# A change to a kernel

A Trainium2 kernel in raw Bass. Each change is traced through the code before it is run; then its result is given, and at the end why.

## The inputs

From the reference program:

~~~python
D_MODEL = 1024
BATCH = 1
SEQ = 512
DEPTH = 1
CHUNK = 64
N_BACK = 8
BAND = (N_BACK + 1) * CHUNK
N_HEADS = 8
HEAD_DIM = 64
ATTN_WIDTH = N_HEADS * HEAD_DIM
REL_CLIP = 256
SG_BLOCK = 128
SG_GROUPS = 4
SG_WIDTH = 512
SG_GROUP_DIM = SG_WIDTH // SG_GROUPS
IN_WIDTH = 3 * ATTN_WIDTH + 2 * SG_WIDTH + 2 * D_MODEL
N_EXPERTS = 32
TOP_K = 4
D_FF = D_MODEL
SWIGLU_LIMIT = 7.0
SWIGLU_ALPHA = 1.702
MOE_BLOCK = 128
EPS = 1e-6
kernel_name = "chunked_attn_gmlp_gated_moe_block"
_drawn_inputs = setup_inputs
def setup_inputs(seed: int = 0) -> dict:
    key = jax.random.key(seed)
    ks = jax.random.split(key, 24)
    f32 = jnp.float32
    def nrm(k, shape, scale):
        return jax.random.normal(k, shape, f32) * scale
    return {
        "x": nrm(ks[0], (BATCH, SEQ, D_MODEL), 1.0),
        "norm1_g": 1.0 + nrm(ks[1], (DEPTH, D_MODEL), 0.02),
        "w_in": nrm(ks[2], (DEPTH, D_MODEL, IN_WIDTH), D_MODEL ** -0.5),
        "q_norm_g": 1.0 + nrm(ks[3], (DEPTH, HEAD_DIM), 0.02),
        "k_norm_g": 1.0 + nrm(ks[4], (DEPTH, HEAD_DIM), 0.02),
        "rel_bias": nrm(ks[5], (DEPTH, N_HEADS, 2 * REL_CLIP + 1), 0.5),
        "sg_ln_g": 1.0 + nrm(ks[6], (DEPTH, SG_WIDTH), 0.02),
        "sg_ln_b": nrm(ks[7], (DEPTH, SG_WIDTH), 0.02),
        "sg_w": nrm(ks[8], (DEPTH, SG_GROUPS, SG_BLOCK, SG_BLOCK), SG_BLOCK ** -0.5),
        "sg_b": 1.0 + nrm(ks[9], (DEPTH, SG_GROUPS, SG_BLOCK), 0.02),
        "w_branch_a": nrm(ks[10], (DEPTH, ATTN_WIDTH, D_MODEL), ATTN_WIDTH ** -0.5),
        "w_branch_b": nrm(ks[11], (DEPTH, SG_WIDTH, D_MODEL), SG_WIDTH ** -0.5),
        "w_out": nrm(ks[12], (DEPTH, D_MODEL, D_MODEL), D_MODEL ** -0.5),
        "norm2_g": 1.0 + nrm(ks[13], (DEPTH, D_MODEL), 0.02),
        "router_w": nrm(ks[14], (DEPTH, D_MODEL, N_EXPERTS), D_MODEL ** -0.5),
        "router_b": nrm(ks[15], (DEPTH, N_EXPERTS), 0.01),
        "w_gate_up": nrm(ks[16], (DEPTH, N_EXPERTS, D_MODEL, 2 * D_FF), D_MODEL ** -0.5),
        "b_gate_up": nrm(ks[17], (DEPTH, N_EXPERTS, 2 * D_FF), 0.01),
        "w_down": nrm(ks[18], (DEPTH, N_EXPERTS, D_FF, D_MODEL), D_FF ** -0.5),
        "b_down": nrm(ks[19], (DEPTH, N_EXPERTS, D_MODEL), 0.01),
    }
def setup_inputs(seed=0):
    import zlib
    import numpy as np
    out = dict(_drawn_inputs(seed))
    spreads = {}
    factors = {'q_norm_g': 3.838,
     'k_norm_g': 4.602,
     'sg_ln_g': 2.678,
     'sg_ln_b': 8.988,
     'sg_b': 2.817,
     'b_gate_up': 8.0,
     'b_down': 8.0,
     'router_b': 3.766}
    for name, (base, spread) in spreads.items():
        noise = np.random.default_rng([zlib.crc32(name.encode()), seed]).standard_normal(out[name].shape)
        drawn = base * np.exp(spread * noise) if base else spread * noise
        out[name] = jnp.asarray(drawn.astype(out[name].dtype))
    for name, factor in factors.items():
        out[name] = (out[name] * factor).astype(out[name].dtype)
    return out
~~~

## The kernel

This version passes the check below. Parts that the changes do not touch are left out, as marked.

~~~python
from contextlib import ExitStack
import concourse.bass as bass
from concourse import mybir
ALU = mybir.AluOpType
ACT = mybir.ActivationFunctionType
AX_X = mybir.AxisListType.X
F32 = mybir.dt.float32
I32 = mybir.dt.int32
U32 = mybir.dt.uint32
P = 128
SLOTS = 12
CHUNK = 2048
REG = 2048
NEG = -1e30
def block_kernel(nc, x, norm1_g, w_in, q_norm_g, k_norm_g, rel_bias, sg_ln_g, sg_ln_b, sg_w, sg_b,
                 w_branch_a, w_branch_b, w_out, norm2_g, router_w, router_b,
                 w_gate_up, b_gate_up, w_down, b_down, out):
    _, S, D = x.shape
    H, REL = rel_bias.shape[1:]
    DH = q_norm_g.shape[1]
    G = sg_w.shape[1]
    SGW = sg_ln_g.shape[1]
    AW = H * DH
    E = router_w.shape[2]
    FF = w_down.shape[2]
    TOPK = 4
    CLIP = (REL - 1) // 2
    LIMIT, ALPHA, EPS = 7.0, 1.702, 1e-6
    T = S // P
# ... lines 30 to 36 stand in the diff
    UNITS = 8 + 4 + 8 + 8 + 4
    U_BASE, B_BASE, A_BASE, O_BASE = 8, 12, 20, 28
# ... lines 39 to 48 left out
    for kind, base, col in (("b", B_BASE, gb0), ("a", A_BASE, ga0)):
        for half in range(2):
# ... lines 51 to 73 left out
    h2_rows = nc.dram_tensor("h2_rows", (S, D), F32, kind="Internal").ap()
    rel_rows = nc.dram_tensor("rel_rows", (H, 5 * P), F32, kind="Internal").ap()
    gu_rows = w_gate_up.rearrange("l e k n -> (l e k) n")
    down_rows = w_down.rearrange("l e k n -> (l e k) n")
    out_rows = out.rearrange("b s d -> (b s) d")
    x_rows = x.rearrange("b s d -> (b s) d")
    with ExitStack() as ctx:
        def sb(name, shape, dt=F32):
            return ctx.enter_context(nc.sbuf_tensor(name, shape, dt))
        def sem(name):
            return ctx.enter_context(nc.semaphore(name))
        ring = sb("ring", [P, SLOTS, CHUNK])
        work = sb("work", [P, 13 * REG])
        def region(r, off, n):
            return work[:, r * REG + off:r * REG + off + n]
# ... lines 89 to 92 left out
        x2 = region(2, 0, 2 * REG).rearrange("p (t d) -> p t d", t=T)
# ... lines 94 to 98 left out
        relM = region(9, 0, 1024).rearrange("p (b n) -> p b n", b=2)
        srow = region(9, 1024, 1024).rearrange("p (b n) -> p b n", b=2)
# ... lines 101 to 107 stand in the diff
        ln_b = region(12, 512, 512)
# ... lines 109 to 118 left out
        TE = T * E
        logits, chosen, weight, hit, before, place_a = (
            rt[:, n * TE:(n + 1) * TE].rearrange("p (t e) -> p t e", t=T) for n in range(6))
# ... lines 122 to 134 left out
        col_code = rt[0:E, 1164:1165]
# ... lines 136 to 156 stand in the diff
        mean = sb("mean", [P, 8])
        smax = sb("smax", [P, 2])
        nmax = sb("nmax", [P, 2])
        ssum = sb("ssum", [P, 2])
        rsum = sb("rsum", [P, 2])
# ... lines 162 to 169 stand in the diff
        PJ = ctx.enter_context(nc.psum_tensor("PJ", [P, 2, 1024], F32))
        SBK = ctx.enter_context(nc.psum_tensor("SBK", [P, 2, 512], F32))
        TT = ctx.enter_context(nc.psum_tensor("TT", [P, 1024], F32))
        PT, PV = TT[:, 0:512], TT[:, 512:1024]
        YD = SBK[:, :, :].rearrange("p b n -> p (b n)")
        arrived = [sem(f"arrived{j}") for j in range(SLOTS)]
        x_in = [sem(f"x_in{t}") for t in range(T)]
        rows_in, bias_in, sgw_in, rel_in_s, ln_in = (sem(n) for n in
            ("rows_in", "bias_in", "sgw_in", "rel_in_s", "ln_in"))
        rel_stored, relM_in, x_again, late_in = (sem(n) for n in ("rel_stored", "relM_in", "x_again", "late_in"))
        pool_made = sem("pool_made")
# ... lines 181 to 183 left out
        bias_turned, bias_ready = sem("bias_turned"), sem("bias_ready")
# ... lines 185 to 199 left out
        x2_ready, x2_sq, x2_var, x2_std, h2_ready = (sem(n) for n in
            ("x2_ready", "x2_sq", "x2_var", "x2_std", "h2_ready"))
        h2_stored, out_stored = sem("h2_stored"), sem("out_stored")
        h2_turned, h2T_ready, logits_ready = sem("h2_turned"), sem("h2T_ready"), sem("logits_ready")
        top_ready, top_exp, chosen_ready, counted = (sem(n) for n in
            ("top_ready", "top_exp", "chosen_ready", "counted"))
        extra_cols, extra_base, extra_hot, extra_ready, routed = (sem(n) for n in
# ... lines 207 to 228 stand in the diff
            return eng.value_load(table[0:1, bass.ds(at, 1)], min_val=0, max_val=most)
        block = ctx.enter_context(nc.Block())
        @block.sync
        def _(sp):
            for t in range(T):
                sp.dma_start(xin[:, t, :], x_rows[t * P:(t + 1) * P, :]).then_inc(x_in[t], 16)
            for c, (kind, col, _) in enumerate(chunks):
                if c >= SLOTS:
                    sp.wait_ge(unit_ready, chunks[c - SLOTS][2])
                if kind == "in":
                    src, n = w_in[0, :, col:col + PAIRC], PAIRC
                elif kind == "o":
                    src, n = w_out[0, :, col:col + PAIRC], PAIRC
                else:
                    src, n = (w_branch_a if kind == "a" else w_branch_b)[0, :, col:col + 512], 512
                sp.dma_start(ring[:, slot(c), :].rearrange("p (k n) -> p k n", n=n),
# ... lines 245 to 251 stand in the diff
                if j < KD:
                    sp.dma_start(ring[:, j, :], gu_rows[bass.ds(e * D + j * P, P), :]).then_inc(arrived[j], 16)
# ... lines 254 to 257 left out
            for j in range(SLOTS):
                sp.wait_ge(unit_ready, chunks[DENSE - SLOTS + j][2])
                expert_chunk(0, j)
# ... lines 261 to 266 stand in the diff
                    used(i - 1, j)
                    expert_chunk(i, j)
            sp.wait_ge(routed, 1)
            n_extra = load(sp, NX_AT, EXTRA)
# ... lines 271 to 279 left out
        def _(pool):
            made = [0]
            def link(ins):
                made[0] += 1
                ins.then_inc(pool_made, 1)
                pool.wait_ge(pool_made, made[0])
# ... lines 286 to 298 left out
            nc.gpsimd.affine_select(out=sgw_rows, in_=sgw_rows, compare_op=ALU.is_ge, fill=0.0, base=0,
                                    pattern=[[0, G], [-1, P]], channel_multiplier=1).then_inc(sgw_masked, 1)
            pool.wait_ge(rel_stored, 16)
            pool.wait_ge(wT_ready, 1)
            for h in range(H):
                if h >= 2:
                    pool.wait_ge(smax_ready, T * (h - 1))
                src = bass.AP(rel_rows.tensor, h * 5 * P, [[1, P], [1, 4 * P]])
                pool.dma_start(relM[:, h % 2, :], src).then_inc(relM_in, 16)
# ... lines 308 to 348 stand in the diff
            with pool.Fori(1, E) as i:
                n, nn = load(pool, i + N_AT, S), load(pool, i + (N_AT + 1), S)
                gather(nn, i + 1)
                scatter(n, i)
# ... lines 353 to 374 stand in the diff
            def link(ins):
                made[0] += 1
                ins.then_inc(act_chain, 1)
                act.wait_ge(act_chain, made[0])
            act.dma_start(rows[0:KD, :], norm1_g.rearrange("l (k p) -> (l k) p", p=P)).then_inc(rows_in, 16)
            for r, g in ((KD, q_norm_g), (KD + 1, k_norm_g)):
                for half in range(2):
                    act.dma_start(rows[r:r + 1, half * DH:(half + 1) * DH], g[0:1, :]).then_inc(rows_in, 16)
            act.dma_start(sgw_rows, sg_w[0].rearrange("g t s -> t g s")).then_inc(sgw_in, 16)
# ... lines 384 to 391 stand in the diff
                if t:
# ... lines 393 to 396 left out
            link(nc.scalar.activation(rstd[:, 0:T], stat[:, 0:T], ACT.Sqrt, bias=eps[:, 0:1], scale=1.0 / D))
# ... lines 398 to 404 stand in the diff
            for u in range(4):
# ... lines 406 to 410 left out
                nc.scalar.activation(scratch, PJ[:, u % 2, :], ACT.Square).then_inc(qk_sq, 1)
# ... lines 412 to 477 left out
            nc.scalar.activation(rstd[:, 0:T], stat[:, 0:T], ACT.Sqrt, bias=eps[:, 0:1],
                                 scale=1.0 / D).then_inc(x2_std, 1)
            for t in range(T):
                act.wait_ge(h2_turned, t + 1)
                nc.scalar.activation(h2T[:, :, t * P:(t + 1) * P],
                                     PJ[:, t % 2, :].rearrange("p (k n) -> p k n", k=KD), ACT.Copy).then_inc(h2T_ready, 1)
            for t in range(T):
                act.wait_ge(top_ready, 1)
# ... lines 486 to 525 stand in the diff
        @block.vector
        def _(dve):
            made = [0]
            def link(ins):
                made[0] += 1
                ins.then_inc(dve_chain, 1)
                dve.wait_ge(dve_chain, made[0])
# ... lines 533 to 667 left out
                link(nc.vector.max_index(top_i[:, t, :], top[:, t, :], logits[:, t, :]))
# ... lines 669 to 675 stand in the diff
                if k == 0:
                    link(nc.vector.tensor_tensor(chosen, ie, idx, ALU.is_equal))
# ... lines 678 to 722 left out
            J = EXTRA + 1
            link(nc.vector.tensor_copy(table[0:1, XE_AT:XE_AT + J], SBK[0:1, 0, 16:16 + J]))
            link(nc.vector.tensor_copy(table[0:1, XB_AT:XB_AT + J], SBK[0:1, 0, 32:32 + J]))
# ... lines 726 to 806 stand in the diff
                    dve.nop()
        @block.tensor
        def _(pe):
            mm = nc.tensor.matmul
            def have(c):
                pe.wait_ge(arrived[slot(c)], 16 * uses(c))
            def wchunk(c, n):
                return ring[:, slot(c), :].rearrange("p (k n) -> p k n", n=n)
# ... lines 815 to 822 stand in the diff
            for g in range(G):
                last = nc.tensor.transpose(SBK[:, 1, g * P:(g + 1) * P], sgw_rows[:, g, :], ident[:])
            last.then_inc(sgw_turned, 1)
            for t in range(T):
# ... lines 827 to 829 left out
                for k in range(KD):
                    last = nc.tensor.transpose(PJ[:, t % 2, k * P:(k + 1) * P], xin[:, t, k * P:(k + 1) * P], ident[:])
# ... lines 832 to 979 left out
            J = EXTRA + 1
            for b in range(3):
                mm(SBK[0:1, 0, 16:16 + J], col_eb[:, 0:1], oh_x[:, b, :], start=(b == 0), stop=(b == 2))
            for b in range(3):
                for again in range(b + 1):
                    mm(SBK[0:1, 0, 32:32 + J], col_eb[:, 1:2], oh_x[:, b, :], start=(b == 0), stop=(b == 2 and again == b))
# ... lines 986 to 1076 stand in the diff
        'w_branch_a', 'w_branch_b', 'w_out', 'norm2_g', 'router_w', 'router_b',
        'w_gate_up', 'b_gate_up', 'w_down', 'b_down']
# ... lines 1079 to 1094 left out
~~~

## The check

Each version is built for the chip and then run in the instruction-level simulator with its race detector on. The run must end, and the outputs must be finite and agree with the reference within bounds. A version can fail by a data race, a semaphore race, a deadlock, NaN or inf, wrong values, a read of memory that it has not written, or a refusal by the build. The simulator fills memory that was never written with NaN and refuses most reads of bytes that still belong to an earlier tile.

## Change 1, to the kernel above

~~~diff
--- before.py
+++ after.py
@@ -30,7 +30,8 @@
     KD = D // P
     FT = FF // P
     HP = H // 2
-    SIZES = (64, 96, 128)
+    SIZES = {64: [(64, 0)], 96: [(64, 0), (32, 512)], 128: [(128, 0)]}
+    ROUNDS = {64: [(0, 0, 256), (0, 256, 256)], 96: [(0, 0, 512), (1, 0, 256)], 128: [(0, 0, 512), (0, 512, 512)]}
     EXTRA = S * TOPK // P - 1
     PAIRC = 256
     assert T == 4 and KD == 8 and FT == 8 and AW == 512 and SGW == 512 and DH == 64 and G == 4
@@ -101,7 +102,7 @@
         prow = region(10, 0, 1024).rearrange("p (b n) -> p b n", b=2)
         pcol = region(10, 1024, 1024).rearrange("p (b n) -> p b n", b=2)
         scratch = region(11, 0, 1024)
-        bias_rows = region(11, 1024, 768).rearrange("p (c n) -> p c n", c=6)
+        bias_rows = region(11, 1024, 512).rearrange("p (c n) -> p c n", c=4)
         gate = region(11, 0, 1024).rearrange("p (b n) -> p b n", b=2)
         gated = region(11, 1024, 512)
         ln_g = region(12, 0, 512)
@@ -136,21 +137,25 @@
         oh_x = rt[0:E, 1170:1170 + 3 * (EXTRA + 1)].rearrange("p (b j) -> p b j", b=3)
         xg = region(9, 0, 1024)
         yrow = region(9, 1024, 1024)
-        xT = region(10, 0, 1024).rearrange("p (k n) -> p k n", k=KD)
-        hh = region(10, 1024, 1024).rearrange("p (m n) -> p m n", m=FT)
-        eg = region(11, 0, 1024).rearrange("p (m n) -> p m n", m=FT)
-        eu = region(11, 1024, 1024).rearrange("p (m n) -> p m n", m=FT)
-        es = region(7, 0, 1024).rearrange("p (m n) -> p m n", m=FT)
-        iota_s = region(8, 0, 512)
-        onehot = region(8, 512, 512).rearrange("p (t n) -> p t n", t=T)
-        yT = region(8, 1024, 1024).rearrange("p (m n) -> p m n", m=KD)
+        xt = region(10, 0, 1024)
+        hh = region(10, 1024, 1024)
+        gs = region(11, 0, 1024)
+        us = region(11, 1024, 1024)
+        eg = region(7, 0, 1024)
+        eu = region(7, 1024, 1024)
+        es = region(6, 0, 1024)
+        slots_128 = region(8, 0, 512)
+        slots_64 = region(8, 512, P)
+        slots_32 = region(8, 640, P)
+        onehot = region(8, 1024, 1024).rearrange("p (b t n) -> p b t n", b=2, t=T)
+        wTe = region(6, 1024, 512)
+        bd_rows = region(1, 0, 1024)
         ident = sb("ident", [P, P])
         ones = sb("ones", [P, P])
         before_m = sb("before_m", [P, P])
         rows = sb("rows", [P, P])
         colT = sb("colT", [P, 10])
-        biasT = sb("biasT", [P, E * 2 * FT + E * KD])
-        bguT, bdT = biasT[:, 0:E * 2 * FT], biasT[:, E * 2 * FT:]
+        bguT = sb("bguT", [P, E * 2 * FT])
         eps = sb("eps", [P, 1])
         stat = sb("stat", [P, 16])
         rstd = sb("rstd", [P, 16])
@@ -162,8 +167,9 @@
         pos = sb("pos", [P, T, E + 1])
         vals = sb("vals", [P, T, E + 1, 2])
         val_e = sb("val_e", [P, T, 2])
-        plan_i = sb("plan_i", [P, 2], I32)
-        plan_w = sb("plan_w", [P, 2])
+        copy_no = sb("copy_no", [P, 2])
+        plan_i = sb("plan_i", [P, 4], I32)
+        plan_w = sb("plan_w", [P, 4])
         tokn = sb("tokn", [P, T])
         table = sb("table", [1, 80], I32)
         N_AT, XE_AT, XB_AT, NX_AT = 0, E + 1, E + 1 + EXTRA + 1, E + 1 + 2 * (EXTRA + 1)
@@ -207,22 +213,25 @@
             ("extra_cols", "extra_base", "extra_hot", "extra_ready", "routed"))
         hot_ready, plan_there, plan_ready = sem("hot_ready"), sem("plan_there"), sem("plan_ready")
         gathered, xg_turned, xT_ready = sem("gathered"), sem("xg_turned"), sem("xT_ready")
-        gu_ready, chunk_used, g_ready, s_ready, hh_ready = (sem(n) for n in
-            ("gu_ready", "chunk_used", "g_ready", "s_ready", "hh_ready"))
-        yd_ready, yT_ready, y_turned, y_ready, scattered = (sem(n) for n in
-            ("yd_ready", "yT_ready", "y_turned", "y_ready", "scattered"))
+        gu_ready, chunk_used, gs_ready, us_ready, turned, turned_read, g_ready, s_ready, hh_ready = (sem(n) for n in
+            ("gu_ready", "chunk_used", "gs_ready", "us_ready", "turned", "turned_read", "g_ready", "s_ready", "hh_ready"))
+        yd_ready, y_ready, scattered = (sem(n) for n in ("yd_ready", "y_ready", "scattered"))
+        weights_turned, wTe_ready, bd_in, bias_added, biased = (sem(n) for n in
+            ("weights_turned", "wTe_ready", "bd_in", "bias_added", "biased"))
         dve_chain, act_chain, pool_chain = sem("dve_chain"), sem("act_chain"), sem("pool_chain")
         def free_before(u):
             return u // 2
         def by_rows(eng, count, body):
-            with eng.If(count < SIZES[0] + 1):
-                body(SIZES[0])
+            with eng.If(count < 65):
+                body(64)
             with eng.Else():
-                with eng.If(count < SIZES[1] + 1):
-                    body(SIZES[1])
+                with eng.If(count < 97):
+                    body(96)
                 with eng.Else():
-                    body(SIZES[2])
+                    body(128)
                 eng.nop()
+        def folded(rows_, b):
+            return rows_.rearrange("s (j n) -> (s j) n", j=P // b)
         def settle(eng):
             eng.wait_ge(routed, 1)
         def load(eng, at, most):
@@ -245,7 +254,7 @@
                              src.rearrange("(k p) n -> p k n", p=P)).then_inc(arrived[slot(c)], 16)
             def used(i, j):
                 if j in (KD - 1, SLOTS - 1):
-                    sp.wait_ge(gu_ready if j < KD else yd_ready, i * 2 + 2)
+                    sp.wait_ge(gu_ready if j < KD else yd_ready, i + 1)
                 else:
                     sp.wait_ge(chunk_used, i * (SLOTS - 2) + (j + 1 if j < KD else j))
             def expert_chunk(e, j):
@@ -261,6 +270,8 @@
             for t in range(T):
                 sp.wait_ge(h2_ready, t + 1)
                 sp.dma_start(h2_rows[t * P:(t + 1) * P, :], h2[:, t, :]).then_inc(h2_stored, 16)
+            for t in range(T):
+                sp.wait_ge(biased, t + 1)
                 sp.dma_start(out_rows[t * P:(t + 1) * P, :], x2[:, t, :]).then_inc(out_stored, 16)
             with sp.Fori(1, E) as i:
                 for j in range(SLOTS):
@@ -308,41 +319,61 @@
                 pool.wait_ge(relM_in, 16 * (h + 1))
                 nc.gpsimd.memset(relM[0:64, h % 2, 0:64], NEG).then_inc(relM_ready, 1)
             pool.wait_ge(unit_ready, A_BASE)
-            link(nc.gpsimd.iota(iota_s, pattern=[[1, S]], base=0, channel_multiplier=0,
-                                allow_small_or_imprecise_dtypes=True))
+            for table_, base, pattern in ((slots_128, 0, [[1, S]]), (slots_64, 0, [[0, 2], [1, 64]]),
+                                          (slots_32, 64, [[0, 4], [1, 32]])):
+                link(nc.gpsimd.iota(table_, pattern=pattern, base=base, channel_multiplier=0,
+                                    allow_small_or_imprecise_dtypes=True))
+            link(nc.gpsimd.memset(region(8, 1024, 1024), 0.0))
+            for j in range(4):
+                link(nc.gpsimd.memset(copy_no[32 * j:32 * j + 32, 0:1], float(j // 2)))
+                link(nc.gpsimd.memset(copy_no[32 * j:32 * j + 32, 1:2], float(j)))
             pool.dma_start(g2, norm2_g[0:1, :].to_broadcast([P, D])).then_inc(late_in, 16)
             pool.dma_start(rw, router_w[0].rearrange("(k p) e -> p k e", p=P)).then_inc(late_in, 16)
             pool.wait_ge(unit_ready, O_BASE)
             for t in range(T):
                 pool.dma_start(x2[:, t, :], x_rows[t * P:(t + 1) * P, :]).then_inc(x_again, 16)
-            link(nc.gpsimd.memset(xg, 0.0))
             pool.wait_ge(unit_ready, UNITS)
             link(nc.gpsimd.iota(iota_e, pattern=[[1, E]], base=0, channel_multiplier=0,
                                 allow_small_or_imprecise_dtypes=True))
             pool.dma_start(rb_all, router_b[0:1, :].to_broadcast([P, E])).then_inc(late_in, 16)
+            pool.dma_start(bd_rows[0:E, :], b_down[0]).then_inc(bd_in, 16)
             pool.wait_ge(h2_stored, 16 * T)
-            pool.wait_ge(out_stored, 16 * T)
             pool.wait_ge(routed, 1)
             def gather(n, item, first=False):
-                def go(rows_):
-                    nc.gpsimd.indirect_dma_start(
-                        out=xg[0:rows_, :], out_offset=None, in_=h2_rows[:, :],
-                        in_offset=bass.IndirectOffsetOnAxis(ap=plan_i[0:rows_, 0:1], axis=0)).then_inc(gathered, 16)
+                def go(size):
+                    blocks = SIZES[size]
+                    for n_, (b, off) in enumerate(blocks):
+                        nc.gpsimd.indirect_dma_start(
+                            out=xg[:, off:off + D * b // P], out_offset=None, in_=folded(h2_rows, b),
+                            in_offset=bass.IndirectOffsetOnAxis(ap=plan_i[:, n_:n_ + 1], axis=0)) \
+                            .then_inc(gathered, 32 // len(blocks))
                 pool.wait_ge(plan_ready, item + 1)
                 if not first:
                     pool.wait_ge(xg_turned, item)
                 settle(pool)
-                by_rows(pool, n, go)
+                if n is None:
+                    go(P)
+                else:
+                    by_rows(pool, n, go)
             def scatter(n, item, first=False):
-                def go(rows_):
-                    nc.gpsimd.indirect_dma_start(
-                        out=out_rows[:, :], out_offset=bass.IndirectOffsetOnAxis(ap=plan_i[0:rows_, 1:2], axis=0),
-                        in_=yrow[0:rows_, :], in_offset=None, compute_op=ALU.add).then_inc(scattered, 16)
+                def go(size):
+                    blocks = SIZES[size]
+                    for n_, (b, off) in enumerate(blocks):
+                        nc.gpsimd.indirect_dma_start(
+                            out=folded(out_rows, b),
+                            out_offset=bass.IndirectOffsetOnAxis(ap=plan_i[:, 2 + n_:3 + n_], axis=0),
+                            in_=yrow[:, off:off + D * b // P], in_offset=None, compute_op=ALU.add) \
+                            .then_inc(scattered, 32 // len(blocks))
                 pool.wait_ge(y_ready, item + 1)
-                if not first:
-                    pool.wait_ge(scattered, item * 16)
+                if first:
+                    pool.wait_ge(out_stored, 16 * T)
+                else:
+                    pool.wait_ge(scattered, item * 32)
                 settle(pool)
-                by_rows(pool, n, go)
+                if n is None:
+                    go(P)
+                else:
+                    by_rows(pool, n, go)
             gather(load(pool, N_AT, S), 0, first=True)
             gather(load(pool, N_AT + 1, S), 1)
             scatter(load(pool, N_AT, S), 0, first=True)
@@ -353,22 +384,12 @@
             n_extra = load(pool, NX_AT, EXTRA)
             with pool.Fori(0, EXTRA) as b:
                 with pool.If(b < n_extra):
-                    pool.wait_ge(plan_ready, b + (E + 2))
-                    pool.wait_ge(xg_turned, b + (E + 1))
-                    settle(pool)
-                    nc.gpsimd.indirect_dma_start(
-                        out=xg, out_offset=None, in_=h2_rows[:, :],
-                        in_offset=bass.IndirectOffsetOnAxis(ap=plan_i[:, 0:1], axis=0)).then_inc(gathered, 16)
-                    pool.wait_ge(y_ready, b + (E + 1))
-                    pool.wait_ge(scattered, b * 16 + E * 16)
-                    settle(pool)
-                    nc.gpsimd.indirect_dma_start(
-                        out=out_rows[:, :], out_offset=bass.IndirectOffsetOnAxis(ap=plan_i[:, 1:2], axis=0),
-                        in_=yrow, in_offset=None, compute_op=ALU.add).then_inc(scattered, 16)
+                    gather(None, b + (E + 1))
+                    scatter(None, b + E)
                 with pool.Else():
                     pool.nop()
-            pool.wait_ge(gathered, n_extra * 16 + (E + 1) * 16)
-            pool.wait_ge(scattered, n_extra * 16 + E * 16)
+            pool.wait_ge(gathered, n_extra * 32 + (E + 1) * 32)
+            pool.wait_ge(scattered, n_extra * 32 + E * 32)
         @block.scalar
         def _(act):
             made = [0]
@@ -384,8 +405,6 @@
             act.dma_start(rel_in[0:H, :], rel_bias[0]).then_inc(rel_in_s, 16)
             act.dma_start(bias_rows[:, 0:4, :], b_gate_up.rearrange("l e (m p) -> (l e m) p", p=P)
                           .rearrange("(c r) p -> r c p", r=P)).then_inc(bias_in, 16)
-            act.dma_start(bias_rows[:, 4:6, :], b_down.rearrange("l e (m p) -> (l e m) p", p=P)
-                          .rearrange("(c r) p -> r c p", r=P)).then_inc(bias_in, 16)
             act.wait_ge(cols_ready, 1)
             for t in range(T):
                 act.wait_ge(x_in[t], 16)
@@ -398,7 +417,7 @@
             act.wait_ge(rel_ready, 1)
             act.dma_start(rel_rows[:, :], rel_out[0:H, :]).then_inc(rel_stored, 16)
             act.wait_ge(bias_turned, 1)
-            nc.scalar.activation(biasT[:], TT[:, 0:768], ACT.Copy).then_inc(bias_ready, 1)
+            nc.scalar.activation(bguT[:], TT[:, 0:512], ACT.Copy).then_inc(bias_ready, 1)
             act.wait_ge(sgw_turned, 1)
             act.wait_ge(ln_in, 48)
             nc.scalar.activation(wT, SBK[:, 1, :].rearrange("p (g n) -> p g n", g=G), ACT.Copy).then_inc(wT_ready, 1)
@@ -486,40 +505,52 @@
                 nc.scalar.activation(prob[:, t, :], top[:, t, 0:TOPK], ACT.Exp, bias=neg_t[:, t:t + 1],
                                      accum_out=psum_t[:, t:t + 1]).then_inc(top_exp, 1)
             act.wait_ge(routed, 1)
+            def gate_rows(item):
+                def go(size):
+                    for n_, (blk, c0, w) in enumerate(ROUNDS[size]):
+                        o = SIZES[size][blk][1] + c0
+                        if n_ == 0:
+                            act.wait_ge(gu_ready, item + 1)
+                        nc.scalar.activation(gs[:, o:o + w], PJ[:, 0, o:o + w], ACT.Copy).then_inc(gs_ready, 1)
+                    for n_, (blk, c0, w) in enumerate(ROUNDS[size]):
+                        o = SIZES[size][blk][1] + c0
+                        act.wait_ge(g_ready, item * 2 + (n_ + 1))
+                        nc.scalar.activation(es[:, o:o + w], eg[:, o:o + w], ACT.Sigmoid, scale=ALPHA).then_inc(s_ready, 1)
+                return go
             def turned_in(item):
-                act.wait_ge(xg_turned, item + 1)
-                nc.scalar.activation(xT, TT[:, :].rearrange("p (k n) -> p k n", k=KD), ACT.Copy).then_inc(xT_ready, 1)
-            def sigmoids(item):
-                def go(n):
-                    for half in range(2):
-                        ms = slice(4 * half, 4 * half + 4)
-                        act.wait_ge(g_ready, item * 2 + (half + 1))
-                        nc.scalar.activation(es[:, ms, 0:n], eg[:, ms, 0:n], ACT.Sigmoid,
-                                             scale=ALPHA).then_inc(s_ready, 1)
+                def go(size):
+                    w = {64: 512, 96: 768, 128: 1024}[size]
+                    act.wait_ge(xg_turned, item + 1)
+                    nc.scalar.activation(xt[:, 0:w], TT[:, 0:w], ACT.Copy).then_inc(xT_ready, 1)
                 return go
             def results(item, first=False):
-                def go(n):
-                    act.wait_ge(y_turned, item + 1)
+                def go(size):
+                    act.wait_ge(yd_ready, item + 1)
                     if not first:
-                        act.wait_ge(scattered, item * 16)
-                    nc.scalar.activation(yrow[0:n, :], TT[0:n, :], ACT.Copy,
-                                         scale=plan_w[0:n, 1:2]).then_inc(y_ready, 1)
+                        act.wait_ge(scattered, item * 32)
+                    for n_, (b, off) in enumerate(SIZES[size]):
+                        w = D * b // P
+                        last = nc.scalar.activation(yrow[:, off:off + w], YD[:, off:off + w], ACT.Copy,
+                                                    scale=plan_w[:, 2 + n_:3 + n_])
+                    last.then_inc(y_ready, 1)
                 return go
-            turned_in(0)
-            n0 = load(act, N_AT, S)
-            by_rows(act, n0, sigmoids(0))
-            turned_in(1)
+            n0, n1 = load(act, N_AT, S), load(act, N_AT + 1, S)
+            by_rows(act, n0, turned_in(0))
+            act.wait_ge(weights_turned, 1)
+            nc.scalar.activation(wTe[0:E, :], PJ[0:E, 0, 0:512], ACT.Copy).then_inc(wTe_ready, 1)
+            by_rows(act, n0, gate_rows(0))
+            by_rows(act, n1, turned_in(1))
             by_rows(act, n0, results(0, first=True))
             with act.Fori(1, E) as i:
-                n = load(act, i + N_AT, S)
-                by_rows(act, n, sigmoids(i))
-                turned_in(i + 1)
+                n, nn = load(act, i + N_AT, S), load(act, i + (N_AT + 1), S)
+                by_rows(act, n, gate_rows(i))
+                by_rows(act, nn, turned_in(i + 1))
                 by_rows(act, n, results(i))
             n_extra = load(act, NX_AT, EXTRA)
             with act.Fori(0, EXTRA) as b:
                 with act.If(b < n_extra):
-                    turned_in(b + (E + 1))
-                    sigmoids(b + E)(P)
+                    turned_in(b + (E + 1))(P)
+                    gate_rows(b + E)(P)
                     results(b + E)(P)
                 with act.Else():
                     act.nop()
@@ -669,7 +700,7 @@
             link(nc.vector.tensor_scalar(neg_t, top[:, :, 0], -1.0, None, ALU.mult))
             nc.vector.tensor_copy(top_f, top_i).then_inc(top_ready, 1)
             dve.wait_ge(top_ready, 1)
-            dve.wait_ge(pool_made, 9 - 1)
+            dve.wait_ge(pool_made, 18)
             for k in range(TOPK):
                 idx = top_f[:, :, k:k + 1].to_broadcast(bc)
                 ie = iota_e.unsqueeze(1).to_broadcast(bc)
@@ -726,81 +757,100 @@
             nc.vector.tensor_copy(table[0:1, NX_AT:NX_AT + 1], SBK[0:1, 0, 48:49]).then_inc(routed, 1)
             dve.wait_ge(routed, 1)
             BASE = made[0]
-            def plan(e, slots, item, base, at):
-                for t in range(T):
-                    dve_i = nc.vector.tensor_scalar(onehot[:, t, :], slots, pos[:, t, bass.ds(e, 1)], None, ALU.is_equal)
-                    dve_i.then_inc(hot_ready, 1)
+            def plan(e, size, item, base, at, slots=None):
+                blocks = SIZES[size]
+                for n_, (b, _) in enumerate(blocks):
+                    of_block = slots if slots is not None else {128: slots_128[:, 0:P], 64: slots_64, 32: slots_32}[b]
+                    for t in range(T):
+                        nc.vector.tensor_scalar(onehot[:, n_, t, :], of_block, pos[:, t, bass.ds(e, 1)], None,
+                                                ALU.is_equal)
                 nc.vector.tensor_copy(val_e[:, :, :], vals[:, :, bass.ds(e, 1), :].rearrange("p t o c -> p t (o c)")) \
                     .then_inc(hot_ready, 1)
                 dve.wait_ge(plan_there, item + 1)
-                nc.vector.tensor_copy(plan_w[:, 0:1], YD[:, 1:2]).then_inc(dve_chain, 1)
+                nc.vector.tensor_copy(plan_w[:, 0:2], YD[:, 0:4].rearrange("p (b c) -> p b c", c=2)[:, :, 1]) \
+                    .then_inc(dve_chain, 1)
                 dve.wait_ge(dve_chain, base + at + 1)
-                nc.vector.tensor_copy(plan_i[:, 0:1], YD[:, 0:1]).then_inc(plan_ready, 1)
+                if size == P:
+                    last = nc.vector.tensor_copy(plan_i[:, 0:1], YD[:, 0:1])
+                else:
+                    for n_, (b, _) in enumerate(blocks):
+                        last = nc.vector.tensor_scalar(plan_i[:, n_:n_ + 1], YD[:, 2 * n_:2 * n_ + 1], float(P // b),
+                                                       copy_no[:, n_:n_ + 1], ALU.mult, ALU.add)
+                last.then_inc(plan_ready, 1)
+            by_rows(dve, load(dve, N_AT, S), lambda size: plan(0, size, 0, BASE, 0))
+            for t in range(T):
+                dve.wait_ge(bias_added, t + 1)
+                nc.vector.tensor_tensor(x2[:, t, :], x2[:, t, :], PJ[:, t % 2, :], ALU.add).then_inc(biased, 1)
             def take_plan(item, base, at, first=False):
                 dve.wait_ge(plan_ready, item + 1)
                 if not first:
-                    dve.wait_ge(scattered, item * 16)
-                nc.vector.tensor_copy(plan_w[:, 1:2], plan_w[:, 0:1]).then_inc(dve_chain, 1)
-                nc.vector.tensor_copy(plan_i[:, 1:2], plan_i[:, 0:1]).then_inc(dve_chain, 1)
+                    dve.wait_ge(scattered, item * 32)
+                nc.vector.tensor_copy(plan_w[:, 2:4], plan_w[:, 0:2]).then_inc(dve_chain, 1)
+                nc.vector.tensor_copy(plan_i[:, 2:4], plan_i[:, 0:2]).then_inc(dve_chain, 1)
                 dve.wait_ge(dve_chain, base + at + 2)
             def finish(e, item, base, at):
-                def go(n):
+                def go(size):
                     c = at
                     def link_(ins):
                         nonlocal c
                         c += 1
                         ins.then_inc(dve_chain, 1)
                         dve.wait_ge(dve_chain, base + c)
-                    for half in range(2):
-                        ms = slice(4 * half, 4 * half + 4)
-                        g_ps = PJ[:, 0, 512 * half:512 * half + 512].rearrange("p (m n) -> p m n", m=4)[:, :, 0:n]
-                        u_ps = PJ[:, 1, 512 * half:512 * half + 512].rearrange("p (m n) -> p m n", m=4)[:, :, 0:n]
-                        bg = bguT[:, bass.ds(e * (2 * FT) + 4 * half, 4)].unsqueeze(2).to_broadcast([P, 4, n])
-                        bu = bguT[:, bass.ds(e * (2 * FT) + (FT + 4 * half), 4)].unsqueeze(2).to_broadcast([P, 4, n])
-                        dve.wait_ge(gu_ready, item * 2 + (half + 1))
-                        link_(nc.vector.tensor_tensor(eg[:, ms, 0:n], g_ps, bg, ALU.add))
-                        nc.vector.tensor_scalar(eg[:, ms, 0:n], eg[:, ms, 0:n], LIMIT, None, ALU.min).then_inc(g_ready, 1)
-                        link_(nc.vector.tensor_tensor(eu[:, ms, 0:n], u_ps, bu, ALU.add))
-                        link_(nc.vector.tensor_scalar(eu[:, ms, 0:n], eu[:, ms, 0:n], LIMIT, -LIMIT, ALU.min, ALU.max))
-                        dve.wait_ge(g_ready, item * 2 + (half + 1))
-                        link_(nc.vector.scalar_tensor_tensor(eu[:, ms, 0:n], eu[:, ms, 0:n], 1.0, eg[:, ms, 0:n],
-                                                             ALU.add, ALU.mult))
-                        dve.wait_ge(s_ready, item * 2 + (half + 1))
-                        nc.vector.tensor_tensor(hh[:, ms, 0:n], eu[:, ms, 0:n], es[:, ms, 0:n], ALU.mult).then_inc(hh_ready, 1)
-                    for half in range(2):
-                        ms = slice(4 * half, 4 * half + 4)
-                        y_ps = YD[:, 512 * half:512 * half + 512].rearrange("p (m n) -> p m n", m=4)[:, :, 0:n]
-                        bd = bdT[:, bass.ds(e * KD + 4 * half, 4)].unsqueeze(2).to_broadcast([P, 4, n])
-                        dve.wait_ge(yd_ready, item * 2 + (half + 1))
-                        nc.vector.tensor_tensor(yT[:, ms, 0:n], y_ps, bd, ALU.add).then_inc(yT_ready, 1)
-                    assert c - at == 8
+                    for n_, (blk, c0, w) in enumerate(ROUNDS[size]):
+                        o = SIZES[size][blk][1] + c0
+                        if n_ == 0:
+                            dve.wait_ge(gu_ready, item + 1)
+                        nc.vector.tensor_copy(us[:, o:o + w], PJ[:, 1, o:o + w]).then_inc(us_ready, 1)
+                    for n_, (blk, c0, w) in enumerate(ROUNDS[size]):
+                        b, off = SIZES[size][blk]
+                        o, J = off + c0, P // b
+                        C = FT // J
+                        def tiles(ap):
+                            return ap.rearrange("p (c j n) -> p c j n", j=J, n=b)
+                        def bias(which):
+                            cols = bguT[:, bass.ds(e * (2 * FT) + which * FT, FT)].rearrange("p (j c) -> p c j", c=C)
+                            return cols[:, c0 // P:(c0 + w) // P, :].unsqueeze(3).to_broadcast([P, w // P, J, b])
+                        g, u, s, h = (a[:, o:o + w] for a in (eg, eu, es, hh))
+                        dve.wait_ge(turned, item * 2 + (n_ + 1))
+                        link_(nc.vector.tensor_tensor(tiles(g), tiles(TT[:, o % 512:o % 512 + w]), bias(0), ALU.add))
+                        nc.vector.tensor_scalar(g, g, LIMIT, None, ALU.min).then_inc(g_ready, 1)
+                        nc.vector.tensor_tensor(tiles(u), tiles(TT[:, 512 + o % 512:512 + o % 512 + w]), bias(1),
+                                                ALU.add).then_inc(turned_read, 1)
+                        dve.wait_ge(turned_read, item * 2 + (n_ + 1))
+                        link_(nc.vector.tensor_scalar(u, u, LIMIT, -LIMIT, ALU.min, ALU.max))
+                        dve.wait_ge(g_ready, item * 2 + (n_ + 1))
+                        link_(nc.vector.scalar_tensor_tensor(u, u, 1.0, g, ALU.add, ALU.mult))
+                        dve.wait_ge(s_ready, item * 2 + (n_ + 1))
+                        nc.vector.tensor_tensor(h, u, s, ALU.mult).then_inc(hh_ready, 1)
+                    assert c - at == 6
                 return go
-            first_slots = iota_s[:, 0:P]
-            plan(0, first_slots, 0, BASE, 0)
-            take_plan(0, BASE, 1, first=True)
-            dve.wait_ge(gathered, 16)
-            plan(1, first_slots, 1, BASE, 3)
-            by_rows(dve, load(dve, N_AT, S), finish(0, 0, BASE, 4))
-            B1, STEP = BASE + 12, 11
+            n0 = load(dve, N_AT, S)
+            B0 = BASE + 1
+            take_plan(0, B0, 0, first=True)
+            dve.wait_ge(gathered, 32)
+            by_rows(dve, load(dve, N_AT + 1, S), lambda size: plan(1, size, 1, B0, 2))
+            by_rows(dve, n0, finish(0, 0, B0, 3))
+            STEP = 9
             with dve.Fori(1, E) as i:
-                base = i * STEP + (B1 - STEP)
+                base = i * STEP + B0
+                n, nn = load(dve, i + N_AT, S), load(dve, i + (N_AT + 1), S)
                 take_plan(i, base, 0)
-                dve.wait_ge(gathered, i * 16 + 16)
-                plan(i + 1, first_slots, i + 1, base, 2)
-                by_rows(dve, load(dve, i + N_AT, S), finish(i, i, base, 3))
-            B2 = B1 + (E - 1) * STEP
+                dve.wait_ge(gathered, i * 32 + 32)
+                by_rows(dve, nn, lambda size: plan(i + 1, size, i + 1, base, 2))
+                by_rows(dve, n, finish(i, i, base, 3))
+            B2 = B0 + E * STEP
             n_extra = load(dve, NX_AT, EXTRA)
             with dve.Fori(0, EXTRA) as b:
                 with dve.If(b < n_extra):
                     e = load(dve, b + XE_AT, E - 1)
                     nb = load(dve, b + XB_AT, 3)
                     base = b * STEP + B2
-                    dve.wait_ge(scattered, b * 16 + E * 16)
-                    dve.wait_ge(gathered, b * 16 + (E + 1) * 16)
-                    plan(e, iota_s[:, bass.ds(nb * P, P)], b + (E + 1), base, 0)
+                    dve.wait_ge(scattered, b * 32 + E * 32)
+                    dve.wait_ge(gathered, b * 32 + (E + 1) * 32)
+                    plan(e, P, b + (E + 1), base, 0, slots=slots_128[:, bass.ds(nb * P, P)])
                     dve.wait_ge(plan_ready, b + (E + 2))
-                    nc.vector.tensor_copy(plan_w[:, 1:2], plan_w[:, 0:1]).then_inc(dve_chain, 1)
-                    nc.vector.tensor_copy(plan_i[:, 1:2], plan_i[:, 0:1]).then_inc(dve_chain, 1)
+                    nc.vector.tensor_copy(plan_w[:, 2:4], plan_w[:, 0:2]).then_inc(dve_chain, 1)
+                    nc.vector.tensor_copy(plan_i[:, 2:4], plan_i[:, 0:2]).then_inc(dve_chain, 1)
                     dve.wait_ge(dve_chain, base + 3)
                     finish(e, b + E, base, 3)(P)
                 with dve.Else():
@@ -815,8 +865,8 @@
             pe.wait_ge(pool_made, 5)
             pe.wait_ge(rows_in, 16 * 5)
             nc.tensor.transpose(SBK[:, 0, 0:KD + 2], rows[0:KD + 2, :], ident[0:KD + 2, 0:KD + 2]).then_inc(cols_turned, 1)
-            pe.wait_ge(bias_in, 32)
-            for c in range(6):
+            pe.wait_ge(bias_in, 16)
+            for c in range(4):
                 last = nc.tensor.transpose(TT[:, c * P:(c + 1) * P], bias_rows[:, c, :], ident[:])
             last.then_inc(bias_turned, 1)
             pe.wait_ge(sgw_masked, 1)
@@ -986,91 +1036,117 @@
             mm(SBK[0:1, 0, 48:49], col_eb[:, 1:2], col_nb, start=True, stop=True).then_inc(extra_ready, 1)
             pe.wait_ge(routed, 1)
             def plan(item):
-                pe.wait_ge(hot_ready, item * (T + 1) + (T + 1))
-                for t in range(T):
-                    last = mm(YD[:, 0:2], onehot[:, t, :], val_e[:, t, :], start=(t == 0), stop=(t == T - 1))
+                pe.wait_ge(hot_ready, item + 1)
+                for n_ in range(2):
+                    for t in range(T):
+                        last = mm(YD[:, 2 * n_:2 * n_ + 2], onehot[:, n_, t, :], val_e[:, t, :], start=(t == 0),
+                                  stop=(t == T - 1))
                 last.then_inc(plan_there, 1)
             def turn_in(item):
-                pe.wait_ge(gathered, item * 16 + 16)
-                for k in range(KD):
-                    last = nc.tensor.transpose(TT[:, k * P:(k + 1) * P], xg[:, k * P:(k + 1) * P], ident[:])
-                last.then_inc(xg_turned, 1)
+                def go(size):
+                    pe.wait_ge(gathered, item * 32 + 32)
+                    for b, off in SIZES[size]:
+                        for c in range(KD * b // P):
+                            at = slice(off + c * P, off + (c + 1) * P)
+                            last = nc.tensor.transpose(TT[:, at], xg[:, at], ident[:])
+                    last.then_inc(xg_turned, 1)
+                return go
             def arrived_in(j, item):
                 pe.wait_ge(arrived[j], item * 16 + 16 * (SLOT_USES[j] + 1))
-            def up(item, j, n):
+            def multiply(dst, lhs, b, off, tile, w, first, last_):
+                J = P // b
+                W, C = D // J, KD // J
+                j_in, c = divmod(tile, C)
+                for col in range(0, W, 512):
+                    for j in range(J):
+                        n = min(W, 512)
+                        ins = mm(dst[j * b:(j + 1) * b, off + col:off + col + n],
+                                 lhs[:, off + c * P + j_in * b:off + c * P + (j_in + 1) * b],
+                                 w[:, j * W + col:j * W + col + n], start=first, stop=last_)
+                return ins
+            def up(item, j, size):
                 arrived_in(j, item)
-                order = [(w, m) for half in range(2) for w in range(2) for m in range(4 * half, 4 * half + 4)]
-                for w, m in order:
-                    last = mm(PJ[:, w, m * P:m * P + n], ring[:, j, (w * FT + m) * P:(w * FT + m + 1) * P], xT[:, j, 0:n],
-                              start=(j == 0 and m % 4 == 0), stop=(j == KD - 1), skip_group_check=True)
-                    if j == KD - 1 and w == 1 and m == 3:
-                        last.then_inc(gu_ready, 1)
-                if j == KD - 1:
-                    last.then_inc(gu_ready, 1)
-                else:
-                    last.then_inc(chunk_used, 1)
+                for b, off in SIZES[size]:
+                    for w in range(2):
+                        last = multiply(PJ[:, w, :], xt, b, off, j, ring[:, j, w * FF:(w + 1) * FF], j == 0, j == KD - 1)
+                last.then_inc(gu_ready if j == KD - 1 else chunk_used, 1)
             def first_up(item):
-                def go(n):
+                def go(size):
                     pe.wait_ge(xT_ready, item + 1)
-                    up(item, 0, n)
+                    up(item, 0, size)
                 return go
             def rest_up(item):
-                def go(n):
+                def go(size):
                     for j in range(1, KD):
-                        up(item, j, n)
+                        up(item, j, size)
+                    for n_, (blk, c0, w) in enumerate(ROUNDS[size]):
+                        o = SIZES[size][blk][1] + c0
+                        pe.wait_ge(gs_ready, item * 2 + (n_ + 1))
+                        pe.wait_ge(us_ready, item * 2 + (n_ + 1))
+                        if n_ and size != 64:
+                            pe.wait_ge(turned_read, item * 2 + n_)
+                        for half, src in enumerate((gs, us)):
+                            for c in range(0, w, P):
+                                to = 512 * half + o % 512 + c
+                                last = nc.tensor.transpose(TT[:, to:to + P], src[:, o + c:o + c + P], ident[:])
+                        last.then_inc(turned, 1)
                 return go
-            def down(item):
-                def go(n):
-                    for j in range(KD, SLOTS):
+            def down(item, js):
+                def go(size):
+                    for j in js:
                         arrived_in(j, item)
-                        if j % 2 == 0:
-                            pe.wait_ge(hh_ready, item * 2 + (1 + (j - KD) // 2))
-                        f = 2 * (j - KD)
-                        for m in range(KD):
+                        for n_, (b, off) in enumerate(SIZES[size]):
+                            if (n_, j) in {64: [(0, 8), (0, 9)], 96: [(0, 8), (1, 8)], 128: [(0, 8), (0, 10)]}[size]:
+                                second = (n_, j) != (0, 8)
+                                pe.wait_ge(hh_ready, item * 2 + (2 if second else 1))
                             for c in range(2):
-                                last = mm(YD[:, m * P:m * P + n],
-                                          ring[:, j, c * D + m * P:c * D + (m + 1) * P], hh[:, f + c, 0:n],
-                                          start=(f + c == 0 and m % 4 == 0), stop=(f + c == FT - 1),
-                                          skip_group_check=True)
-                            if j == SLOTS - 1 and m % 4 == 3:
-                                last.then_inc(yd_ready, 1)
-                        if j < SLOTS - 1:
-                            last.then_inc(chunk_used, 1)
-                    for m in range(KD):
-                        if m % 4 == 0:
-                            pe.wait_ge(yT_ready, item * 2 + (1 + m // 4))
-                            settle(pe)
-                        last = nc.tensor.transpose(TT[0:n, m * P:(m + 1) * P], yT[:, m, 0:n], ident[:])
-                    last.then_inc(y_turned, 1)
+                                f = 2 * (j - KD) + c
+                                last = multiply(YD, hh, b, off, f, ring[:, j, c * D:(c + 1) * D], f == 0, f == FT - 1)
+                        last.then_inc(yd_ready if j == SLOTS - 1 else chunk_used, 1)
                 return go
+            def item_tail(item, n, nn):
+                by_rows(pe, n, down(item, (8, 9)))
+                pe.wait_ge(turned_read, item * 2 + 2)
+                by_rows(pe, nn, turn_in(item + 1))
+                by_rows(pe, n, down(item, (10, 11)))
+            n0, n1 = load(pe, N_AT, S), load(pe, N_AT + 1, S)
             plan(0)
-            turn_in(0)
-            n0 = load(pe, N_AT, S)
+            for t in range(T):
+                last = nc.tensor.transpose(PJ[0:E, 0, t * P:(t + 1) * P], weight[:, t, :], ident[:])
+            last.then_inc(weights_turned, 1)
+            by_rows(pe, n0, turn_in(0))
+            pe.wait_ge(wTe_ready, 1)
+            pe.wait_ge(bd_in, 16)
+            for t in range(T):
+                if t >= 2:
+                    pe.wait_ge(biased, t - 1)
+                for c in range(2):
+                    last = mm(PJ[:, t % 2, c * 512:(c + 1) * 512], wTe[0:E, t * P:(t + 1) * P],
+                              bd_rows[0:E, c * 512:(c + 1) * 512], start=True, stop=True)
+                last.then_inc(bias_added, 1)
+            pe.wait_ge(biased, T)
             by_rows(pe, n0, first_up(0))
             plan(1)
             by_rows(pe, n0, rest_up(0))
-            turn_in(1)
-            pe.wait_ge(xT_ready, 2)
-            by_rows(pe, n0, down(0))
+            item_tail(0, n0, n1)
             with pe.Fori(1, E) as i:
-                n = load(pe, i + N_AT, S)
+                n, nn = load(pe, i + N_AT, S), load(pe, i + (N_AT + 1), S)
                 by_rows(pe, n, first_up(i))
+                pe.wait_ge(y_ready, i)
                 plan(i + 1)
                 by_rows(pe, n, rest_up(i))
-                pe.wait_ge(y_ready, i)
-                turn_in(i + 1)
-                pe.wait_ge(xT_ready, i + 2)
-                by_rows(pe, n, down(i))
+                item_tail(i, n, nn)
             n_extra = load(pe, NX_AT, EXTRA)
             with pe.Fori(0, EXTRA) as b:
                 with pe.If(b < n_extra):
+                    pe.wait_ge(y_ready, b + E)
                     plan(b + (E + 1))
-                    pe.wait_ge(y_ready, b + E)
-                    turn_in(b + (E + 1))
+                    turn_in(b + (E + 1))(P)
+                    first_up_b = b + E
                     pe.wait_ge(xT_ready, b + (E + 2))
-                    for j in range(KD):
-                        up(b + E, j, P)
-                    down(b + E)(P)
+                    up(first_up_b, 0, P)
+                    rest_up(first_up_b)(P)
+                    down(first_up_b, (8, 9, 10, 11))(P)
                 with pe.Else():
                     pe.nop()
 _INS = ['x', 'norm1_g', 'w_in', 'q_norm_g', 'k_norm_g', 'rel_bias', 'sg_ln_g', 'sg_ln_b', 'sg_w', 'sg_b',
~~~

### Trace

1. The hunks in order:
- `SIZES`/`ROUNDS`: row classes 64, 96 and 128, with blocks and two turn-back rounds.
- `bias_rows`, `bguT`: the `b_down` part is removed.
- Regions 6, 7, 8, 10, 11 and 1: new `xt`, `gs`, `us`, `eg`, `eu`, `es`, slot tables, `onehot`, `wTe`, `bd_rows`.
- `plan_i`, `plan_w` grow to 4 columns; `copy_no` is new.
- Semaphores `gs_ready`, `us_ready`, `turned`, `turned_read`, `bias_added`, `biased` and others.
- SP: `used` counts; `out` stores after `biased`.
- Pool: slot iotas, `copy_no`, folded gather and scatter, 32 per item.
- ScalarE: `gate_rows`, `turned_in`, `results`.
- VectorE: per-block `plan`, `finish` by rounds.
- TensorE: `multiply` with tokens stationary, transposes into TT, bias product in PJ.

2. Pool count. `dve.wait_ge(pool_made, 18)`: the old total was 8, of which `iota_s`, the `xg` memset and `iota_e` were 3, so 5 come before. Now 5 + 3 iotas + 1 memset + 8 `copy_no` memsets + `iota_e` = 18. It agrees.

3. Is the folding right? For b=64, J=2 and `folded` gives rows `token*2+j` of 512. `plan_i = YD*2 + copy_no[:,0]`, where column 0 is partition//64. For b=32, the factor is 4 and column 1 is partition//32. Slot tables give s for 64 and 64+s for 32. Transposing column block c of a folded row gives tile j*C+c; `divmod(tile, C)` inverts that. The bias view `(j c) -> c j` uses the same numbering. Outputs start at partitions 0/64 or 0/32/64/96, which the Trainium skill's TensorE page allows. The values close.

4. Weight slots. `chunk_used` is raised for j=0..6 and 8, 9, 10: ten per item, equal to `SLOTS - 2`. `used` asks for j+1 below KD and j above: slot 8 asks i*10+8, and its increment is the eighth. Slots 7 and 11 use `gu_ready`/`yd_ready` at i+1, one increment each. It closes.

5. Chain values. `plan` adds 1; item 0 uses BASE+1. `take_plan` adds 2, `plan(1)` 1 and `finish` 6 (three links in each of two rounds), 9 in all, equal to `STEP`. Item i starts at B0+9i. Extras: 1+2+6 = 9. It closes.

6. Does the order of items wait on itself? Item 0: TensorE `plan(0)`, then Pool `gather` 0, `turn_in(0)`, xT_ready 1. VectorE adds the bias rows to `x2` before `plan(1)`, and TensorE produces `bias_added` before `plan(1)` too. `gather` 1 needs plan_ready 2 and xg_turned 1. `turn_in(1)` follows turned_read 2. Item 1: `y_ready` 1 comes from `results(0)`, after yd_ready 1. No cycle.

7. `plan_i` initial bytes. With class 64 or 128, only `plan_i[:, 0:1]` is written, yet `take_plan` copies `plan_i[:, 0:2]`. Unless expert 0 falls in class 96, or an omitted line fills it, column 1 is unwritten at the first copy. The copied column 3 is used only in class 96, after `plan` has written column 1. As an int32 copy its bits are no floating NaN on the way, so the value is harmless; whether the read itself is refused is open.

8. `hot_ready` now rises once, on the `val_e` copy, after the `onehot` writes. The Trainium skill's PSUM page calls the VectorE queue strict FIFO, so the later instruction starts behind them; a strict statement on completion of the earlier writes is not given. `onehot[:, 1]` in class 64 holds memset zeros or old finite values. Both groups of `plan` close before the next begins in the bank.

9. PJ reads. `gate_rows` reads PJ[:,0], `us` reads PJ[:,1]: different banks. TensorE has passed `gu_ready` and only transposes into TT then. Before the next item it has waited on both second increments. It closes.

10. TT rounds, class 128. Round 0: o=0, w=512, gate to TT 0:512 and up to TT 512:1024. Round 1: o=512, `o % 512` = 0, same columns; `turned_read` at item*2+1 is awaited first. VectorE increments it on the up read, after the linked gate read. Class 96: round 1 is o=512, w=256, TT 0:256 and 512:768, also behind the wait. Both close.

11. TT rounds, class 64. `if n_ and size != 64:` skips the wait. Round 0 puts gate in TT 0:256 and up in TT 512:768. Round 1 has o=256: `to` = 256, 384 for gate and 768, 896 for up. Do they share a bank with what VectorE reads? TT is 1024 fp32 per partition, two banks: 0:512 and 512:1024. Round 1's writes land in the same two banks and all four quadrants as round 0's reads.

12. Can anything else order those? Before round 1, TensorE waits only for `gs_ready` and `us_ready` at item*2+2. VectorE gives its second `us_ready` before it waits for `turned` item*2+1, and ScalarE gives its second `gs_ready` before its first `g_ready` wait. So when `last.then_inc(turned, 1)` of round 0 fires, VectorE begins `tensor_tensor(tiles(g), tiles(TT[:, 0:256]), ...)` while TensorE goes on to transpose into TT 256:512. The bytes are disjoint, but the Trainium skill's PSUM page says a TensorE write and a VectorE read in one bank and quadrant at once collide, disjoint columns included. Nothing orders the pair.

13. Is class 64 reached? 512*4 assignments over 32 experts average 64, so some expert has at most 64 rows. It is reached in practice on any draw.

14. Class 96 scatter. Two accumulating DMAs go out with no wait between them. Full slots name different tokens. What empty slots name depends on the left-out lines that fill `pos`. If slots of both blocks named one token, both DMAs would read and rewrite its row. The Trainium skill's DMA page says nothing holds those bytes and two DMAs are not ordered. That would be a second unordered pair.

15. Down rounds. Class 64: f=0,1 use hh columns 0:256 after hh_ready +1, f=2,3 use 256:512 after +2. Class 96 block 1 waits +2 at j=8. Class 128 waits +2 at j=10 for f=4. `turn_in(item+1)` follows turned_read item*2+2. These close.

16. Weighing: the arithmetic, counts and queue order hold. The class 64 TT collision is met at the first expert with at most 64 rows, on the ordinary schedule; a scatter overlap rests on left-out lines; the unwritten `plan_i` column is weaker. The forecast is an unordered pair of accesses, first a PSUM bank conflict in TT.

Verdict before the run: it fails with a data race (chance of passing: 32 in 100).

### Result

The version failed with a data race.

~~~text
PsumBankConflict: PSUM bank conflict (core 0): DVE READ(TT) and the earlier PE WRITE(TT) both use PSUM bank 6, partitions 0-31, and nothing orders them: the earlier instruction is PE instruction #1222 and engine DVE is only synchronized with PE instructions through #1220.
Prior Instruction I-4690 :  PE Matmult out=[dt.float32@TT_set+384:[[1024, 128], [1, 128]]] in=[dt.float32@ident_set:[[128, 128], [1, 128]], dt.float32@work_set+22912:[[26624, 128], [1, 128]]] start_tensor_calc=True stop_tensor_calc=True is_transpose=True tile_size=(128, 128) tile_position=(0, 0) 
Current Instruction I-2421 : DVE TensorTensor out=[dt.float32@work_set+14336:[[26624, 128], [1, 256]]] in=[dt.float32@TT_set:[[1024, 128], [1, 256]], dt.float32@bguT_set:R[DVE_tmp_2426][[512, 128], [1, 2], [4, 2], [0, 64]]] op=AluOpType.add  update:S[dve_chain]++1
~~~

## Why change 1 failed

Another version passed the same check. Against the failing version:

~~~diff
--- before.py
+++ after.py
@@ -230,6 +230,8 @@
                 with eng.Else():
                     body(128)
                 eng.nop()
+        def turned_at(size, n_):
+            return (512 * n_, 512 * n_ + 256) if size == 64 else (0, 512)
         def folded(rows_, b):
             return rows_.rearrange("s (j n) -> (s j) n", j=P // b)
         def settle(eng):
@@ -810,11 +812,12 @@
                         def bias(which):
                             cols = bguT[:, bass.ds(e * (2 * FT) + which * FT, FT)].rearrange("p (j c) -> p c j", c=C)
                             return cols[:, c0 // P:(c0 + w) // P, :].unsqueeze(3).to_broadcast([P, w // P, J, b])
+                        g_at, u_at = turned_at(size, n_)
                         g, u, s, h = (a[:, o:o + w] for a in (eg, eu, es, hh))
                         dve.wait_ge(turned, item * 2 + (n_ + 1))
-                        link_(nc.vector.tensor_tensor(tiles(g), tiles(TT[:, o % 512:o % 512 + w]), bias(0), ALU.add))
+                        link_(nc.vector.tensor_tensor(tiles(g), tiles(TT[:, g_at:g_at + w]), bias(0), ALU.add))
                         nc.vector.tensor_scalar(g, g, LIMIT, None, ALU.min).then_inc(g_ready, 1)
-                        nc.vector.tensor_tensor(tiles(u), tiles(TT[:, 512 + o % 512:512 + o % 512 + w]), bias(1),
+                        nc.vector.tensor_tensor(tiles(u), tiles(TT[:, u_at:u_at + w]), bias(1),
                                                 ALU.add).then_inc(turned_read, 1)
                         dve.wait_ge(turned_read, item * 2 + (n_ + 1))
                         link_(nc.vector.tensor_scalar(u, u, LIMIT, -LIMIT, ALU.min, ALU.max))
@@ -836,6 +839,7 @@
                 n, nn = load(dve, i + N_AT, S), load(dve, i + (N_AT + 1), S)
                 take_plan(i, base, 0)
                 dve.wait_ge(gathered, i * 32 + 32)
+                settle(dve)
                 by_rows(dve, nn, lambda size: plan(i + 1, size, i + 1, base, 2))
                 by_rows(dve, n, finish(i, i, base, 3))
             B2 = B0 + E * STEP
@@ -1085,9 +1089,9 @@
                         pe.wait_ge(us_ready, item * 2 + (n_ + 1))
                         if n_ and size != 64:
                             pe.wait_ge(turned_read, item * 2 + n_)
-                        for half, src in enumerate((gs, us)):
+                        for at, src in zip(turned_at(size, n_), (gs, us)):
                             for c in range(0, w, P):
-                                to = 512 * half + o % 512 + c
+                                to = at + c
                                 last = nc.tensor.transpose(TT[:, to:to + P], src[:, o + c:o + c + P], ident[:])
                         last.then_inc(turned, 1)
                 return go
~~~

The failing pair is in class 64. `ROUNDS[64]` has two rounds of 256 columns. In round 0 the gate tiles go to `TT[:, 0:256]` and the up tiles to 512:768. In round 1, `to = 512 * half + o % 512 + c` with `o` = 256 gives 256 and 384, then 768 and 896. TT is two banks, 0:512 and 512:1024, so both rounds share both banks.

`if n_ and size != 64:` skips the only wait for VectorE's reads. The second increments of `gs_ready` and `us_ready` do not depend on those reads: VectorE gives its own before it waits for `turned`, and ScalarE gives its own before its first `g_ready` wait. Round 0's `turned` therefore releases the gate read of 0:256 while TensorE transposes into the same bank. The message shows this: a write at `TT_set+384` from `work_set+22912` (11*2048 + 384, `gs` column 384) against a read of 256 columns at `TT_set`, bank 6.

`turned_at`, used by both engines, puts all of round 0 in 0:512 and all of round 1 in 512:1024. That cures the fault: the unordered accesses are now in different banks.

The deciding rule is in the message and in the PSUM page of the Trainium skill: a TensorE write and a VectorE read in one bank and quadrant collide even at disjoint columns. A chip can raise `PSUM_COLLISION` and return wrong data when the two overlap; not run.

The trace in hindsight. Steps 11 and 12 decided it: they name the skipped wait, the shared bank and the semaphores that fail to order the pair, and columns 256:512 contain the reported 384.



Step 7 rests on left-out lines, since a fill of `plan_i` may be among them. The passing version keeps that copy, so the check did not refuse it, though whether column 1 was unwritten stays open.

Step 14's pair of accumulating DMAs is also unchanged in the passing version. Whether the two share a row leans on unseen lines that fill `pos` and `vals`.

To carry over. When a change drops a wait because two rounds use disjoint PSUM columns, convert the columns to 512-float banks and check that the next round's TensorE writes miss every bank that VectorE may still be reading.
